# Clean-up of the debug-output path in the two-block hybrid kernel: the program signature, the intermediate-tensor copies and the closing wait

A Trainium2 kernel in raw Bass, reviewed for correctness before it was run.

## The reference

~~~python
import jax, jax.numpy as jnp
from jax import lax
import numpy as np
import jax
import jax.numpy as jnp
D_MODEL = 2048
BATCH = 1
SEQ = 256
DEPTH = 1
N_META = 16
SB_HEADS = 8
SB_HEAD_DIM = D_MODEL // 16
SB_WIDTH = SB_HEADS * SB_HEAD_DIM
POOL_WINDOWS = (2, 4, 8, 16)
POOL_GROUPS = len(POOL_WINDOWS)
POOL_WIDTH = D_MODEL // 2
POOL_GROUP_DIM = POOL_WIDTH // POOL_GROUPS
Q_BLOCK = 128
RMS_EPS = 1e-6
IN_SIZES = (SB_WIDTH, SB_WIDTH, SB_WIDTH, SB_WIDTH, POOL_WIDTH, POOL_WIDTH, D_MODEL, D_MODEL)
IN_COLS = sum(IN_SIZES)
def rmsnorm(x, gain):
    xf = x.astype(jnp.float32)
    y = xf * lax.rsqrt(jnp.mean(xf * xf, axis=-1, keepdims=True) + RMS_EPS)
    return (y * gain.astype(jnp.float32)).astype(x.dtype)
def stick_breaking_block(q_blk, k_pre, v_pre, q0):
    nq = q_blk.shape[1]
    nk = k_pre.shape[1]
    z = jnp.einsum('bqhd,bkhd->bhqk', q_blk.astype(jnp.float32), k_pre.astype(jnp.float32)) * (SB_HEAD_DIM ** -0.5)
    qpos = q0 + jnp.arange(nq)
    kpos = jnp.arange(nk)
    causal = kpos[None, :] < qpos[:, None]
    log_1m_beta = jnp.where(causal, jax.nn.log_sigmoid(-z), 0.0)
    between = lax.cumsum(log_1m_beta, axis=3, reverse=True) - log_1m_beta
    a = jnp.where(causal, jnp.exp(jax.nn.log_sigmoid(z) + between), 0.0)
    o = jnp.einsum('bhqk,bkhd->bqhd', a, v_pre.astype(jnp.float32))
    return o
def stick_breaking_attention(q, k, v):
    L = q.shape[1]
    bounds = [(0, N_META)] + [(s, min(s + Q_BLOCK, L)) for s in range(N_META, L, Q_BLOCK)]
    outs = [stick_breaking_block(q[:, s:e], k[:, :e], v[:, :e], s) for (s, e) in bounds]
    return jnp.concatenate(outs, axis=1)
def multiscale_pool(u):
    L = u.shape[1]
    wmax = max(POOL_WINDOWS)
    c = jnp.cumsum(jnp.pad(u, ((0, 0), (wmax, 0), (0, 0))), axis=1)
    steps = jnp.arange(1, L + 1, dtype=jnp.float32)[None, :, None]
    outs = []
    for g, w in enumerate(POOL_WINDOWS):
        sl = slice(g * POOL_GROUP_DIM, (g + 1) * POOL_GROUP_DIM)
        win_sum = c[:, wmax:, sl] - c[:, wmax - w:wmax - w + L, sl]
        cnt = jnp.minimum(steps, float(w))
        outs.append(win_sum / cnt - u[:, :, sl])
    return jnp.stack(outs, axis=2)
def hybrid_layer(x, gain, w_in, pool_w, pool_scale, w_attn_up, w_pool_up, w_out):
    B, L, _ = x.shape
    h = rmsnorm(x, gain)
    zin = h @ w_in.astype(h.dtype)
    cuts = np.cumsum(IN_SIZES)[:-1].tolist()
    q, k, v, g_attn, u, g_pool, m_attn, m_pool = jnp.split(zin, cuts, axis=-1)
    q = q.reshape(B, L, SB_HEADS, SB_HEAD_DIM)
    k = k.reshape(B, L, SB_HEADS, SB_HEAD_DIM)
    v = v.reshape(B, L, SB_HEADS, SB_HEAD_DIM)
    o_attn = stick_breaking_attention(q, k, v).reshape(B, L, SB_WIDTH)
    o_attn = (o_attn * jax.nn.silu(g_attn.astype(jnp.float32))).astype(x.dtype)
    y_attn = o_attn @ w_attn_up.astype(x.dtype)
    pooled = multiscale_pool(u.astype(jnp.float32))
    mixed = jnp.einsum('blgc,gcd->blgd', pooled, pool_w.astype(jnp.float32)).reshape(B, L, POOL_WIDTH)
    o_pool = (mixed * pool_scale.astype(jnp.float32) * jax.nn.silu(g_pool.astype(jnp.float32))).astype(x.dtype)
    y_pool = o_pool @ w_pool_up.astype(x.dtype)
    merged = jax.nn.sigmoid(m_attn) * y_attn + jax.nn.sigmoid(m_pool) * y_pool
    return x + merged @ w_out.astype(x.dtype)
def first_inputs(seed: int = 0) -> dict:
    key = jax.random.key(seed)
    ks = jax.random.split(key, 10)
    f32 = jnp.float32
    x = jax.random.normal(ks[0], (BATCH, SEQ, D_MODEL), f32)
    meta_tokens = jax.random.normal(ks[1], (N_META, D_MODEL), f32)
    norm_gain = 1.0 + 0.02 * jax.random.normal(ks[2], (DEPTH, D_MODEL), f32)
    w_in = jax.random.normal(ks[3], (DEPTH, D_MODEL, IN_COLS), f32) * D_MODEL ** -0.5
    pool_w = jax.random.normal(ks[4], (DEPTH, POOL_GROUPS, POOL_GROUP_DIM, POOL_GROUP_DIM), f32) * POOL_GROUP_DIM ** -0.5
    pool_scale = 1.0 + 0.1 * jax.random.normal(ks[5], (DEPTH, POOL_WIDTH), f32)
    w_attn_up = jax.random.normal(ks[6], (DEPTH, SB_WIDTH, D_MODEL), f32) * SB_WIDTH ** -0.5
    w_pool_up = jax.random.normal(ks[7], (DEPTH, POOL_WIDTH, D_MODEL), f32) * POOL_WIDTH ** -0.5
    w_out = jax.random.normal(ks[8], (DEPTH, D_MODEL, D_MODEL), f32) * D_MODEL ** -0.5
    final_gain = 1.0 + 0.02 * jax.random.normal(ks[9], (D_MODEL,), f32)
    return {"x": x, "meta_tokens": meta_tokens, "norm_gain": norm_gain, "w_in": w_in,
            "pool_w": pool_w, "pool_scale": pool_scale, "w_attn_up": w_attn_up,
            "w_pool_up": w_pool_up, "w_out": w_out, "final_gain": final_gain}
def first_block(x, meta_tokens, norm_gain, w_in, pool_w, pool_scale, w_attn_up, w_pool_up, w_out, final_gain):
    B = x.shape[0]
    meta = jnp.broadcast_to(meta_tokens.astype(x.dtype)[None], (B, N_META, x.shape[2]))
    hs = jnp.concatenate([meta, x], axis=1)
    for layer in range(DEPTH):
        hs = hybrid_layer(hs, norm_gain[layer], w_in[layer], pool_w[layer], pool_scale[layer],
                          w_attn_up[layer], w_pool_up[layer], w_out[layer])
    return rmsnorm(hs, final_gain)[:, N_META:]
CHUNK = 64
RET_HEADS = 8
RET_DK = D_MODEL // 16
RET_DV = D_MODEL // RET_HEADS
GDN_HEADS = 16
GDN_DK = D_MODEL // GDN_HEADS
GDN_DV = D_MODEL // GDN_HEADS
CONV_K = 4
XATTN_HEADS = 4
XATTN_DH = D_MODEL // XATTN_HEADS
MEM_TOKENS = 256
D_FF = 4 * D_MODEL
ROPE_THETA = 10000.0
NORM_EPS = 1e-6
GDN_QKV = 2 * GDN_HEADS * GDN_DK + GDN_HEADS * GDN_DV
IN_SPLITS = (RET_HEADS * RET_DK, RET_HEADS * RET_DK, RET_HEADS * RET_DV, RET_HEADS * RET_DV,
             GDN_QKV, GDN_HEADS, GDN_HEADS, GDN_HEADS * GDN_DV, D_MODEL, D_MODEL)
IN_WIDTH = sum(IN_SPLITS)
def rms_norm(x, g):
    xf = x.astype(jnp.float32)
    y = xf * lax.rsqrt(jnp.mean(xf * xf, axis=-1, keepdims=True) + NORM_EPS)
    return (y * g.astype(jnp.float32)).astype(x.dtype)
def l2_normalize(t):
    return t * lax.rsqrt(jnp.sum(t * t, axis=-1, keepdims=True) + 1e-6)
def rope(t, positions):
    d = t.shape[-1]
    inv_freq = 1.0 / (ROPE_THETA ** (jnp.arange(0, d, 2, dtype=jnp.float32) / d))
    ang = positions.astype(jnp.float32)[..., None] * inv_freq
    cos = jnp.cos(ang)[:, :, None, :]
    sin = jnp.sin(ang)[:, :, None, :]
    t1, t2 = t[..., : d // 2], t[..., d // 2:]
    return jnp.concatenate([t1 * cos - t2 * sin, t1 * sin + t2 * cos], axis=-1)
def to_chunks(t):
    b, s, h, d = t.shape
    return t.reshape(b, s // CHUNK, CHUNK, h, d).transpose(1, 0, 3, 2, 4)
def from_chunks(t):
    n, b, h, c, d = t.shape
    return t.transpose(1, 0, 3, 2, 4).reshape(b, n * c, h, d)
def causal_conv(t, w):
    c = t.shape[-1]
    return lax.conv_general_dilated(
        t, w.astype(t.dtype)[:, None, :], window_strides=(1,),
        padding=[(CONV_K - 1, 0)], dimension_numbers=("NWC", "WIO", "NWC"),
        feature_group_count=c)
def retention_chunked(q, k, v):
    b, _, h, dk = q.shape
    dv = v.shape[-1]
    idx = jnp.arange(CHUNK, dtype=jnp.float32)
    log_gamma = jnp.log1p(-jnp.exp2(-5.0 - jnp.arange(RET_HEADS, dtype=jnp.float32)))
    intra_decay = jnp.exp(log_gamma[:, None, None] * jnp.abs(idx[:, None] - idx[None, :]))
    q_decay = jnp.exp(log_gamma[:, None] * (idx + 1.0))[:, :, None]
    k_decay = jnp.exp(log_gamma[:, None] * (CHUNK - 1.0 - idx))[:, :, None]
    chunk_decay = jnp.exp(log_gamma * CHUNK)[:, None, None]
    def step(state, xs):
        q_i, k_i, v_i = xs
        scores = jnp.einsum("bhid,bhjd->bhij", q_i, k_i) * intra_decay
        o = (jnp.einsum("bhij,bhje->bhie", scores, v_i)
             + jnp.einsum("bhid,bhde->bhie", q_i * q_decay, state))
        state = state * chunk_decay + jnp.einsum("bhjd,bhje->bhde", k_i * k_decay, v_i)
        return state, o
    s0 = jnp.zeros((b, h, dk, dv), jnp.float32)
    _, o = lax.scan(step, s0, (to_chunks(q), to_chunks(k), to_chunks(v)))
    return from_chunks(o)
def gated_delta_chunked(q, k, v, g, beta):
    b, _, h, dk = q.shape
    dv = v.shape[-1]
    qc, kc, vc = to_chunks(q), to_chunks(k), to_chunks(v)
    gc = to_chunks(g[..., None])[..., 0]
    bc = to_chunks(beta[..., None])
    cum_g = jnp.cumsum(gc, axis=-1)
    causal = jnp.tril(jnp.ones((CHUNK, CHUNK), dtype=bool))
    strict = jnp.tril(jnp.ones((CHUNK, CHUNK), dtype=bool), -1)
    decay = jnp.exp(jnp.where(causal, cum_g[..., :, None] - cum_g[..., None, :], -jnp.inf))
    kb = kc * bc
    eye = jnp.eye(CHUNK, dtype=jnp.float32)
    m = jnp.where(strict, jnp.einsum("nbhid,nbhjd->nbhij", kb, kc) * decay, 0.0)
    t = lax.linalg.triangular_solve(eye + m, jnp.broadcast_to(eye, m.shape),
                                    left_side=True, lower=True, unit_diagonal=True)
    u = t @ (vc * bc)
    w = t @ (kb * jnp.exp(cum_g)[..., None])
    qk = jnp.einsum("nbhid,nbhjd->nbhij", qc, kc) * decay
    def step(state, xs):
        q_i, k_i, u_i, w_i, g_i, qk_i = xs
        v_new = u_i - w_i @ state
        o = (q_i * jnp.exp(g_i)[..., None]) @ state + qk_i @ v_new
        g_last = g_i[..., -1:]
        state = (state * jnp.exp(g_last)[..., None]
                 + jnp.einsum("bhcd,bhce->bhde", k_i * jnp.exp(g_last - g_i)[..., None], v_new))
        return state, o
    s0 = jnp.zeros((b, h, dk, dv), jnp.float32)
    _, o = lax.scan(step, s0, (qc, kc, u, w, cum_g, qk))
    return from_chunks(o)
def hybrid_mixer(h, positions, w_in, conv_w, a_log, dt_bias, ret_gn_g, gdn_norm_g, w_out):
    f32 = jnp.float32
    b, s, _ = h.shape
    proj = h @ w_in
    (rq, rk, rv, rg, gqkv, ga, gb, gz, gate_a, gate_b) = jnp.split(
        proj, np.cumsum(IN_SPLITS)[:-1].tolist(), axis=-1)
    rq = rope(rq.astype(f32).reshape(b, s, RET_HEADS, RET_DK), positions)
    rk = rope(rk.astype(f32).reshape(b, s, RET_HEADS, RET_DK), positions) * (RET_DK ** -0.5)
    rv = rv.astype(f32).reshape(b, s, RET_HEADS, RET_DV)
    yr = retention_chunked(rq, rk, rv)
    mu = jnp.mean(yr, axis=-1, keepdims=True)
    var = jnp.mean(jnp.square(yr - mu), axis=-1, keepdims=True)
    yr = (yr - mu) * lax.rsqrt(var + 1e-5) * ret_gn_g.astype(f32).reshape(RET_HEADS, RET_DV)
    yr = jax.nn.silu(rg.astype(f32)) * yr.reshape(b, s, RET_HEADS * RET_DV)
    gqkv = jax.nn.silu(causal_conv(gqkv, conv_w)).astype(f32)
    gq, gk, gv = jnp.split(gqkv, [GDN_HEADS * GDN_DK, 2 * GDN_HEADS * GDN_DK], axis=-1)
    gq = l2_normalize(gq.reshape(b, s, GDN_HEADS, GDN_DK)) * (GDN_DK ** -0.5)
    gk = l2_normalize(gk.reshape(b, s, GDN_HEADS, GDN_DK))
    gv = gv.reshape(b, s, GDN_HEADS, GDN_DV)
    beta = jax.nn.sigmoid(gb.astype(f32))
    log_a = -jnp.exp(a_log.astype(f32)) * jax.nn.softplus(ga.astype(f32) + dt_bias.astype(f32))
    yg = gated_delta_chunked(gq, gk, gv, log_a, beta)
    yg = yg * lax.rsqrt(jnp.mean(yg * yg, axis=-1, keepdims=True) + NORM_EPS) * gdn_norm_g.astype(f32)
    yg = jax.nn.silu(gz.astype(f32)) * yg.reshape(b, s, GDN_HEADS * GDN_DV)
    merged = jax.nn.sigmoid(gate_a.astype(f32)) * yr + jax.nn.sigmoid(gate_b.astype(f32)) * yg
    return merged.astype(h.dtype) @ w_out
def cross_attention(h, mem_n, w_q, w_kv, w_o):
    f32 = jnp.float32
    b, s, _ = h.shape
    q = (h @ w_q).reshape(b, s, XATTN_HEADS, XATTN_DH).astype(f32)
    k, v = jnp.split(mem_n @ w_kv, 2, axis=-1)
    k = k.reshape(b, -1, XATTN_HEADS, XATTN_DH).astype(f32)
    v = v.reshape(b, -1, XATTN_HEADS, XATTN_DH).astype(f32)
    scores = jnp.einsum("bshd,bmhd->bhsm", q, k) * (XATTN_DH ** -0.5)
    p = jax.nn.softmax(scores, axis=-1)
    o = jnp.einsum("bhsm,bmhd->bshd", p, v).reshape(b, s, D_MODEL).astype(h.dtype)
    return o @ w_o
def second_inputs(seed: int = 0) -> dict:
    key = jax.random.key(seed)
    ks = jax.random.split(key, 24)
    f32 = jnp.float32
    def dense(k, shape, fan_in):
        return jax.random.normal(k, shape, f32) * (fan_in ** -0.5)
    def gain(k, shape):
        return 1.0 + 0.02 * jax.random.normal(k, shape, f32)
    dt = jnp.exp(jax.random.uniform(ks[5], (DEPTH, GDN_HEADS), f32)
                 * (jnp.log(0.1) - jnp.log(0.001)) + jnp.log(0.001))
    return {
        "x": jax.random.normal(ks[0], (BATCH, SEQ, D_MODEL), f32),
        "mem": jax.random.normal(ks[1], (BATCH, MEM_TOKENS, D_MODEL), f32),
        "positions": jnp.broadcast_to(jnp.arange(SEQ, dtype=jnp.int32), (BATCH, SEQ)),
        "norm_mix_g": gain(ks[2], (DEPTH, D_MODEL)),
        "w_in": dense(ks[3], (DEPTH, D_MODEL, IN_WIDTH), D_MODEL),
        "conv_w": dense(ks[4], (DEPTH, CONV_K, GDN_QKV), CONV_K),
        "gdn_a_log": jnp.log(jax.random.uniform(ks[6], (DEPTH, GDN_HEADS), f32, 1.0, 16.0)),
        "gdn_dt_bias": dt + jnp.log(-jnp.expm1(-dt)),
        "ret_gn_g": gain(ks[7], (DEPTH, RET_HEADS * RET_DV)),
        "gdn_norm_g": gain(ks[8], (DEPTH, GDN_DV)),
        "w_out": dense(ks[9], (DEPTH, D_MODEL, D_MODEL), D_MODEL),
        "norm_x_g": gain(ks[10], (DEPTH, D_MODEL)),
        "norm_mem_g": gain(ks[11], (DEPTH, D_MODEL)),
        "w_xq": dense(ks[12], (DEPTH, D_MODEL, D_MODEL), D_MODEL),
        "w_xkv": dense(ks[13], (DEPTH, D_MODEL, 2 * D_MODEL), D_MODEL),
        "w_xo": dense(ks[14], (DEPTH, D_MODEL, D_MODEL), D_MODEL),
        "norm_ffn_g": gain(ks[15], (DEPTH, D_MODEL)),
        "w_ff1": dense(ks[16], (DEPTH, D_MODEL, D_FF), D_MODEL),
        "w_ff2": dense(ks[17], (DEPTH, D_FF, D_MODEL), D_FF),
        "norm_final_g": gain(ks[18], (D_MODEL,)),
    }
def second_block(x, mem, positions, norm_mix_g, w_in, conv_w, gdn_a_log, gdn_dt_bias,
              ret_gn_g, gdn_norm_g, w_out, norm_x_g, norm_mem_g, w_xq, w_xkv, w_xo,
              norm_ffn_g, w_ff1, w_ff2, norm_final_g):
    for l in range(DEPTH):
        h = rms_norm(x, norm_mix_g[l])
        x = x + hybrid_mixer(h, positions, w_in[l], conv_w[l], gdn_a_log[l], gdn_dt_bias[l],
                             ret_gn_g[l], gdn_norm_g[l], w_out[l])
        h = rms_norm(x, norm_x_g[l])
        mem_n = rms_norm(mem, norm_mem_g[l])
        x = x + cross_attention(h, mem_n, w_xq[l], w_xkv[l], w_xo[l])
        h = rms_norm(x, norm_ffn_g[l])
        x = x + jnp.square(jax.nn.relu(h @ w_ff1[l])) @ w_ff2[l]
    return rms_norm(x, norm_final_g)
def setup_inputs(seed=0):
    out = dict(first_inputs(seed))
    for name, value in second_inputs(seed + 1).items():
        if name != "x":
            out[name + "_2"] = value
    return out
def reference(
    x, meta_tokens, norm_gain, w_in, pool_w, pool_scale, w_attn_up, w_pool_up, w_out,
    final_gain, mem_2, positions_2, norm_mix_g_2, w_in_2, conv_w_2, gdn_a_log_2, gdn_dt_bias_2,
    ret_gn_g_2, gdn_norm_g_2, w_out_2, norm_x_g_2, norm_mem_g_2, w_xq_2, w_xkv_2, w_xo_2,
    norm_ffn_g_2, w_ff1_2, w_ff2_2, norm_final_g_2,
):
    x = first_block(
        x, meta_tokens, norm_gain, w_in, pool_w, pool_scale, w_attn_up, w_pool_up, w_out,
        final_gain,
    )
    return second_block(
        x, mem_2, positions_2, norm_mix_g_2, w_in_2, conv_w_2, gdn_a_log_2, gdn_dt_bias_2,
        ret_gn_g_2, gdn_norm_g_2, w_out_2, norm_x_g_2, norm_mem_g_2, w_xq_2, w_xkv_2, w_xo_2,
        norm_ffn_g_2, w_ff1_2, w_ff2_2, norm_final_g_2,
    )
_drawn_inputs = setup_inputs
def setup_inputs(seed=0):
    import zlib
    import numpy as np
    out = dict(_drawn_inputs(seed))
    spreads = {}
    factors = {'norm_gain': 4.155,
     'norm_mix_g_2': 3.348,
     'ret_gn_g_2': 8.0,
     'gdn_norm_g_2': 8.0,
     'norm_x_g_2': 8.0,
     'norm_mem_g_2': 8.0,
     'norm_ffn_g_2': 13.912,
     'norm_final_g_2': 7.729}
    for name, (base, spread) in spreads.items():
        noise = np.random.default_rng([zlib.crc32(name.encode()), seed]).standard_normal(out[name].shape)
        drawn = base * np.exp(spread * noise) if base else spread * noise
        out[name] = jnp.asarray(drawn.astype(out[name].dtype))
    for name, factor in factors.items():
        out[name] = (out[name] * factor).astype(out[name].dtype)
    return out
~~~

## The kernel before

This version passed the check below.

Parts that the change does not touch are left out, as marked.

~~~python
import numpy as np
import concourse.bass as bass
from concourse import mybir
ALU = mybir.AluOpType
ACT = mybir.ActivationFunctionType
F32 = mybir.dt.float32
F32R = mybir.dt.float32r
I32 = mybir.dt.int32
P = 128
D = 2048
NT = 16
T = 256
META = 16
L = T + META
UNIT = 2048
PI = float(np.pi)
def pairs():
    out = []
    def add(tag, i, src, c0, nu=2, r0=0, kt=8, nc=256):
        out.append((tag, i, src, r0, c0, nu, kt, nc))
    for j in range(4):
        add("u", j, "w_in", 4096 + 256 * j)
# ... lines 23 to 69 left out
VEC = {}
for _name, _n in (("norm_gain", 16), ("final_gain", 16), ("norm_mix_g_2", 16), ("norm_x_g_2", 16),
                  ("norm_mem_g_2", 16), ("norm_ffn_g_2", 16), ("norm_final_g_2", 16), ("pool_scale", 8),
                  ("ret_gn_g_2", 16), ("gdn_norm_g_2", 1), ("conv_w_2", 192), ("dt", 16), ("alog", 16)):
    VEC[_name] = (sum(n for _, n in VEC.values()), _n)
NVEC = sum(n for _, n in VEC.values())
CON = {}
for _name, _n in (("ident", 128), ("ones", 128), ("nones", 128), ("ntri", 128), ("ltc", 128), ("su", 128),
                  ("strict", 128), ("rot", 128), ("eye", 64), ("m1", 64), ("m2", 64), ("m4", 64), ("m8", 64),
                  ("m16", 64), ("m32", 64), ("invf", 1), ("eps6", 1), ("eps5", 1), ("eps12", 1)):
    CON[_name] = (sum(n for _, n in CON.values()), _n)
NCON = sum(n for _, n in CON.values())
def constants():
    c = np.zeros((P, NCON), np.float32)
    p = np.arange(P)[:, None]
    f = np.arange(P)[None, :]
    same = (p // 64) == (f // 64)
    tab = {
        "ident": p == f, "ones": np.ones((P, P)), "nones": -np.ones((P, P)), "ntri": -1.0 * (p >= f),
        "ltc": (p <= f) & same, "su": (p > f) & same, "strict": (f < p) & same,
        "eye": p % 64 == f[:, 0:64], "rot": 1.0 * (p == f - 64) - 1.0 * (p == f + 64),
        "invf": (1.0 / (np.float32(10000.0) ** (np.arange(0, 128, 2, dtype=np.float32) / np.float32(128))))[
            np.arange(P) % 64][:, None],
        "eps6": np.full((P, 1), 1e-6), "eps5": np.full((P, 1), 1e-5), "eps12": np.full((P, 1), 1e-12),
    }
    for d in (1, 2, 4, 8, 16, 32):
        r, g = p % 64, f[:, 0:64]
        tab[f"m{d}"] = -1.0 * ((r // (2 * d) == g // (2 * d)) & (g % (2 * d) >= d) & (r % (2 * d) < d))
    for name, v in tab.items():
        o, n = CON[name]
        c[:, o:o + n] = v
    lg = np.log1p(-np.exp2(-5.0 - np.arange(8)))
    dec = np.zeros((P, 8, 384), np.float32)
    n = np.arange(256)
    for mt in range(2):
        m = mt * 128 + np.arange(128)
        w = np.exp(lg[None, :, None] * np.abs(n[None, None, :] - m[:, None, None]))
        w = w * ((m[:, None, None] // 64) <= (n[None, None, :] // 64))
        if mt == 0:
            dec[:, :, 0:256] = w
        else:
            dec[:, :, 256:384] = w[:, :, 128:256]
    return c, dec.reshape(P, 8 * 384)
def program(nc, A, dbg=None):
    PE, AC, DV, PO, SP = "tensor", "scalar", "vector", "gpsimd", "sync"
    queue = {e: [] for e in (PE, AC, DV, PO, SP)}
    count = {}
    seen = {e: {} for e in queue}
    sems = {}
    def sem(name):
        if name not in sems:
            sems[name] = nc.alloc_semaphore("s_" + name)
            count[name] = 0
        return sems[name]
    for e in (PE, AC, DV, PO):
        sem(e)
    def flat(ts):
        for t in ts:
            if t is None:
                continue
            if isinstance(t, list):
                yield from flat(t)
            else:
                yield t
    def wait(e, ts):
        for name, v in flat(ts):
            if seen[e].get(name, 0) < v:
                seen[e][name] = v
                queue[e].append(lambda q, s=sems[name], v=v: q.wait_ge(s, v))
    def op(e, ts, f, inc=True):
        wait(e, ts)
        if not inc:
            queue[e].append(f)
            return None
        count[e] += 1
        queue[e].append(lambda q, s=sems[e]: f(q).then_inc(s, 1))
        return (e, count[e])
    def dma(e, ts, name, out, in_):
        s = sem(name)
        wait(e, ts)
        count[name] += 16
        queue[e].append(lambda q: q.dma_start(out, in_).then_inc(s, 16))
        return (name, count[name])
    def now():
        return [(e, count[e]) for e in (PE, AC, DV, PO) if count[e]]
    base = (nc.sbuf_base + 63) // 64 * 64
# ... lines 156 to 169 left out
    RAW, SPL = 3, 3
# ... lines 171 to 175 left out
    X, _ = fixed([P, NT, T], F32, "X")
    con, con_off = fixed([P, NCON], F32, "con")
    vec, _ = fixed([P, NVEC], F32, "vec")
    NTMP = 4
# ... lines 180 to 198 left out
    bank = [nc.alloc_psum_tensor(f"bank{i}", [P, 512], F32) for i in range(8)]
    bfree = [None] * 8
    turn = {"main": 0, "side": 0, "tmp": 0}
    MAIN, SIDE = [0, 1, 2, 3], [4, 5, 6, 7]
# ... lines 203 to 210 left out
            if b not in held:
                return b
    tfree = [None] * NTMP
    kept = set()
    def tmp(keep=False):
        while True:
            turn["tmp"] += 1
            i = turn["tmp"] % NTMP
            if i not in kept:
                break
        if keep:
            kept.add(i)
            assert len(kept) < NTMP
        return i, tmps[i]
    def give(i, t):
        kept.discard(i)
        tfree[i] = t
    def C(name):
        o, n = CON[name]
        return con[:, o:o + n]
    def V(name, i, n=1):
        o = VEC[name][0]
        return vec[:, o + i:o + i + n]
    def act(ts, out, in_, func, **kw):
        return op(AC, ts, lambda q: q.activation(out, in_, func, **kw))
    def tt(ts, out, a, b, o):
        return op(DV, ts, lambda q: q.tensor_tensor(out, a, b, o))
    def ts_(ts, out, a, s1, s2, o0, o1=None):
        if o1 is None:
            return op(DV, ts, lambda q: q.tensor_scalar(out, a, s1, None, o0))
        return op(DV, ts, lambda q: q.tensor_scalar(out, a, s1, s2, o0, o1))
    def stt(ts, out, a, s, b, o0, o1):
        return op(DV, ts, lambda q: q.scalar_tensor_tensor(out=out, in0=a, scalar=s, in1=b, op0=o0, op1=o1))
    def cp(ts, out, a):
        return op(DV, ts, lambda q: q.tensor_copy(out, a))
    def mm(ts, out, lhsT, rhs, start=True, stop=True, last=False):
        return op(PE, ts, lambda q: q.matmul(out, lhsT, rhs, start=start, stop=stop, skip_group_check=True), inc=last)
    def tr(ts, out, in_, ident=None, last=False):
        return op(PE, ts, lambda q: q.transpose(out, in_, C("ident") if ident is None else ident), inc=last)
    def split(ts, hi, lo, src):
        a = act(ts, hi, src, ACT.Copy)
        return tt([a], lo, src, hi.bitcast(F32), ALU.subtract)
    dumps = []
    def dump(name, ap):
        if dbg and name in dbg:
            dumps.append(dma(SP, now(), "dbg_" + name, dbg[name], ap))
    units = []
    for pi, (tag, idx, src, r0, c0, nu, kt, ncol) in enumerate(pairs()):
        for k in range(nu):
            units.append((pi, k, kt, ncol))
    state = {"dma": 0, "hi": 0, "lo": 0, "next": 0}
    loaded, hi_done, lo_done, used = {}, {}, {}, {}
    def load_to(n):
        while state["dma"] < min(n, len(units)):
            j = state["dma"]
            state["dma"] += 1
            _, _, kt, ncol = units[j]
            w = kt * ncol
            if j == 0:
                loaded[j] = [dma(SP, [], f"first{k}", raw[0][:, c], A["wall"][0, :, c]) for k, c in enumerate(halves(0))]
            else:
                t = dma(SP, [lo_done.get(j - RAW)], f"raw{j % RAW}", raw[j % RAW][:, 0:w], A["wall"][j, :, 0:w])
                loaded[j] = [t, t]
    def halves(j):
        _, _, kt, ncol = units[j]
        w = kt * ncol // 2
        return [slice(0, w), slice(w, 2 * w)]
    def hi_to(n):
        while state["hi"] < min(n, len(units)):
            j = state["hi"]
            state["hi"] += 1
            load_to(j + 1)
            hi_done[j] = [act([loaded[j][k], used.get(j - SPL)], whi[j % SPL][:, c], raw[j % RAW][:, c], ACT.Copy)
                          for k, c in enumerate(halves(j))]
    def lo_to(n):
        while state["lo"] < min(n, 2 * len(units)):
            j, k = divmod(state["lo"], 2)
            state["lo"] += 1
            hi_to(j + 1)
            c = halves(j)[k]
            t = tt([hi_done[j][k], loaded[j][k]], wlo[j % SPL][:, c], raw[j % RAW][:, c], whi[j % SPL][:, c].bitcast(F32), ALU.subtract)
            lo_done.setdefault(j, []).append(t)
            if k == 1:
                load_to(j + 1 + RAW)
    def split_to(n):
        lo_to(2 * n)
    gens = []
    def slot():
# ... lines 299 to 309 left out
    def pair(kind, tag, H, evac):
# ... lines 311 to 315 left out
        for k in range(nu):
# ... lines 317 to 323 left out
            for i in range(kt):
                w0 = [free, hi_done[j][2 * i // kt], lo_done[j][2 * i // kt]]
                for m in range(1 if kind == "G" else 2):
                    hh, hl, tok = H(k * kt + i)
                    assert tok, (tag, k, i)
                    first = k == 0 and i == 0 and (m == 0 or kind == "W")
                    end_ = k == nu - 1 and i == kt - 1
                    if kind == "G":
                        out = bank[bs[0]][0:ncol, 0:T]
# ... lines 333 to 342 left out
                    for x, (a, b) in enumerate(mul):
                        last = (m == 1 or kind == "G") and i == kt - 1 and x == 2
                        t_ = mm([w0, tok], out, a, b, start=first and x == 0, stop=end_ and x == 2, last=last)
                if (j, i) in hooks:
                    hooks[j, i]()
# ... lines 348 to 356 left out
            slot()
            if not (lazy[0] and k == nu - 1):
                lo_to(2 * (j + SPL))
    lazy = [False]
# ... lines 361 to 428 left out
    def gained(k, n, src, gain, ts):
        hi, lo = Ahi[:, k * n:(k + 1) * n], Alo[:, k * n:(k + 1) * n]
        a = act([ts, t_vec], hi, src, ACT.Copy, scale=gain)
        atok[k] = stt([a], lo, src, gain, hi.bitcast(F32), ALU.mult, ALU.subtract)
    t_vec = dma(AC, [], "vec", vec[:, :], A["vec"])
    ar = Arena(arena0)
    q0 = ar.off
    qT = ar.get([P, 8, T])
    kT = ar.get([P, 8 * L + 112])
    v = ar.get([P, 3, 1024])
    Macc = ar.get([P, NT, T])
    Macc_end = ar.off
    spb = [ar.get([P, 416]) for _ in range(2)]
# ... lines 442 to 454 left out
    def load_hs(i, j):
        return dma(SP, [], f"hs{i}", hs[:, i:j, :], A["hsT"][:, i:j, :])
    t_hs = [load_hs(0, 2)]
    load_to(1)
# ... lines 459 to 461 left out
    t_hs = [t_hs[n] for n in [0] * 2 + [1] * 4 + [2] * 4 + [3] * 6]
    t_con = dma(SP, [], "con", con[:, :], A["con"])
    load_to(3)
    t_pw, t_x = [], []
    def load_rest():
        t_pw.append(dma(SP, [], "pw", poolw[:, :, :], A["poolw"]))
        t_x.append(dma(SP, [], "x", X[:, :, :], A["xT"]))
    for k in range(NT):
        gained(k, L, hs[:, k, :], V("norm_gain", k), [t_hs[k]])
# ... lines 471 to 482 left out
    last = tt([last], acc0[:, 0:L], acc0[:, 0:L], acc0[:, L:2 * L], ALU.add)
    hs_done = now()
    def first_factor():
        b = side()
# ... lines 487 to 495 left out
    def first():
        t_r0.append(first_factor())
        t_first.extend(hs_done + now())
    t_first = []
    hooks[1, 6] = first
# ... lines 501 to 544 left out
    def g_mix():
        for g in range(4):
            b = side()
            for m in range(2):
                for k in range(2):
                    t = mm([bfree[b], t_pw, pooltok[2 * g + k]], bank[b][:, m * T:(m + 1) * T],
                           poolw[:, 2 * g + k, m * 128:(m + 1) * 128], pooled[:, 2 * g + k, :],
                           start=m == 0 and k == 0, stop=k == 1, last=k == 1)
            i, x = tmp()
            for m in range(2):
# ... lines 555 to 558 left out
            yield
        mixdone.extend(now())
    mixdone = []
    gens.append(g_mix())
# ... lines 563 to 600 left out
    COLS = [(0, 256, 0), (256, 400, 112), (400, 416, 240)]
# ... lines 602 to 661 left out
    SIDE.append(3)
    v_done = now()
    gens.append(g_heads())
    sg = {}
# ... lines 666 to 671 left out
    def M2(j):
        return Macc[:, 2 * j:2 * j + 2, :].rearrange("p a b -> p (a b)")
    def ev_pu(bs, t, j):
        i, g = sg[0]
# ... lines 676 to 681 left out
    drain()
    t_pu = now()
    def ev_ga(bs, t, j):
        i, x = tmp()
# ... lines 686 to 713 left out
    def ev_res(norm):
        def f(bs, t, j):
# ... lines 716 to 718 left out
            if norm is not None:
                late.append(j)
                if 1 < len(late) and j < 7:
                    k = late.pop(0)
                    norm.j = k
# ... lines 724 to 749 left out
    ST = ar.get([P, 2, 384])
# ... lines 751 to 762 left out
    nn = ar.get([P, T])
    t_bar = now()
    t_pos = dma(PO, t_bar, "pos", pi32[:, :], A["pos"])
    t_dec = dma(PO, t_bar, "dec", dec[:, :, :].rearrange("p a b -> p (a b)"), A["dec"])
    accm = ar.get([P, 512])
    Mm = ar.get([P, NT, T])
# ... lines 769 to 772 left out
    rb2 = rs2.unsqueeze(1).broadcast_to([P, 2, T])
    t_mem = dma(PO, now(), "mem", Mm[:, :, :], A["memT"])
    nm = Norm(accm, now())
    trig = {}
    def g_trig():
# ... lines 778 to 780 left out
        MAGIC = 12582912.0
# ... lines 782 to 789 left out
        PI_IN = 3.1415925
# ... lines 791 to 800 left out
    gens.append(g_trig())
    t_g12 = tt([t_vec, now()], g12[:, :], V("final_gain", 0, 16), V("norm_mix_g_2", 0, 16), ALU.mult)
    n1, n2 = Norm(acc[0], now()), Norm(acc[1], now())
    class Both:
        def add(self, src, ts):
# ... lines 806 to 815 left out
            k = late.pop(0)
            norm.j = k
            norm.add(X2(k), xtok[k])
    for j in range(8):
        lazy[0] = j == 7
        pair("T", "wo", HA("t"), ev_res(both))
        lazy[0] = False
        if j < 4:
            for m in range(2):
                nm.add(Mm[:, 4 * j + 2 * m:4 * j + 2 * m + 2, :].rearrange("p a b -> p (a b)"), t_mem)
        if j == 4:
            nm.fold()
            gens.append(g_mem())
    drain()
    t_bar = now()
    a_read = [(PE, count[PE])]
    for k in range(NT):
        gained(k, T, X[:, k, :], g12[:, k:k + 1], [xtok[k // 2], t_g12, a_read])
        if k == 3:
            flush(both)
    def g_factors():
        yield
        yield
        for n in (n2, n1):
            n.fold()
        n2.tok = stt([n1.tok, n2.tok], acc[1][:, 0:T], acc[0][:, 0:T], 1e-6, acc[1][:, 0:T], ALU.mult, ALU.add)
        b = side()
        t2 = n2.sums(bank[b][:, 0:T], bfree[b])
        t2 = act([t2], rs2, bank[b][:, 0:T], ACT.Ln, scale=1.0 / D, bias=C("eps12"))
        t2 = act([t2], rs2, rs2, ACT.Exp, scale=-0.5)
        bfree[b] = precise([t2, t2], rs2, bank[b][:, 0:T], 1.0 / D, 1e-12, acc[1][:, T:2 * T])
        fac["mix"] = bfree[b][1]
        yield
        fac["tok"] = n2.by_token(ftok[:, :], 1e-12, [], gtm[:, 0, 0:2])
        yield
        t_r = n1.finish(rs[:, :], [])
        rprev["yn"] = now()
        for k in range(NT):
            xtok[k // 2] = stt([atok[k], t_r], X[:, k, :], X[:, k, :], V("final_gain", k), rs[:, :], ALU.mult, ALU.mult)
            if k % 2 == 1:
                yield
        rprev["ST"] = xtok[7]
        dump("x1", X[:, :, :])
    rprev = {"rr": None, "ST": None, "yn": None}
    gens.append(g_factors())
    Macc = Macc2
    gt = {}
    def ev_gab(bs, t, j):
        i, x = tmp(True)
        a = tt([t, tfree[i], fac["mix"]], x[0:32, 0:T], bs[0][0:32, 0:T], rs2[0:32, :], ALU.mult)
        gens.append(g_gab(i, x, a))
        return a
    def g_gab(i, x, a):
        yield
        s = side()
        for k in range(2):
            t = tr([a, bfree[s], t_con], bank[s][:, 32 * k:32 * (k + 1)], x[0:32, k * 128:(k + 1) * 128], C("ident")[0:32, 0:32], last=k == 1)
        give(i, t)
        b = bank[s][:, 0:64].rearrange("p (t c) -> p t c", t=2)
        o = VEC["dt"][0]
        dtb = vec[:, o:o + 16].unsqueeze(1).broadcast_to([P, 2, 16])
        a1 = tt([t, t_bar, t_vec], gtm[:, :, :], b[:, :, 0:16], dtb, ALU.add)
        a2 = act([t, t_bar, a1], beta[:, :, :], b[:, :, 16:32], ACT.Sigmoid)
        a3 = act([a1], gtm2[:, :, :], gtm[:, :, :], ACT.Abs)
        a3 = act([a3], gtm2[:, :, :], gtm2[:, :, :], ACT.Exp, scale=-1.0)
        a3 = act([a3], gtm2[:, :, :], gtm2[:, :, :], ACT.Ln, bias=1.0)
        a4 = act([t_vec, t_bar], ea[:, :], V("alog", 0, 16), ACT.Exp)
        a5 = stt([a3], gtm[:, :, :], gtm[:, :, :], 0.0, gtm2[:, :, :], ALU.max, ALU.add)
        gt["la"] = stt([a5, a4], la[:, :, :], gtm[:, :, :], -1.0, ea[:, :].unsqueeze(1).broadcast_to([P, 2, 16]),
                       ALU.mult, ALU.mult)
        gt["beta"] = a2
        bfree[s] = [a1, a2]
        yield
        yield
        yield
        yield
        s = side()
        for k in range(2):
            mm([gt["la"], bfree[s], t_con], bank[s][:, k * 16:(k + 1) * 16], C("ltc"), la[:, k, :])
            t = mm([], bank[s][:, 32 + k * 16:32 + (k + 1) * 16], C("su"), la[:, k, :], last=k == 1)
        c = bank[s][:, 0:32].rearrange("p (t c) -> p t c", t=2)
        x1 = act([t], cum[:, :, :], c, ACT.Copy)
        x2 = act([t], e2[:, :, :], bank[s][:, 32:64].rearrange("p (t c) -> p t c", t=2), ACT.Exp)
        x3 = act([x1], bg[:, :, :], cum[:, :, :], ACT.Exp)
        x4 = tt([x3, gt["beta"]], bg[:, :, :], bg[:, :, :], beta[:, :, :], ALU.mult)
        bfree[s] = x2
        gt["cum"], gt["e2"], gt["bg"] = x1, x2, x4
        yield
    rtok = {}
# ... lines 905 to 936 left out
    def g_ret(h):
# ... lines 938 to 940 left out
        for n in range(2):
# ... lines 942 to 944 left out
            i, x = tmp()
            x3 = x[:, :].rearrange("p (a b) -> p a b", a=2)
            a1 = tt([t, trig["sin"], tfree[i]], x3, bank[b][:, :].rearrange("p (a b) -> p a b", a=2), s2, ALU.mult)
            bfree[b] = a1
            a2 = tt([rtok[n, h], trig["cos"], rprev["rr"], t_bar], rr[n][:, :, :], src[:, :, :], c2, ALU.mult)
            rfree[n, h] = [a2, t]
            a3 = tt([a1, a2], rr[n][:, :, :], rr[n][:, :, :], x3, ALU.add)
            tfree[i] = a3
            rt.append(a3)
# ... lines 954 to 965 left out
        V_ = rv[h % 2]
# ... lines 967 to 996 left out
        for e in range(2):
            b = side()
            for d in range(2):
                for n in range(2):
                    t = tr([ys, bfree[b], t_con], bank[b][:, d * T + n * 128:d * T + (n + 1) * 128],
                           yn[:, 2 * e + n, d * 128:(d + 1) * 128], last=d == 1 and n == 1)
            for d in range(2):
                k = 4 * h + 2 * e + d
                m = stt([t, rtok["g", h, e]], Macc[:, k, :], bank[b][:, d * T:(d + 1) * T], V("ret_gn_g_2", k),
                        Gt[h % 2][:, 2 * e + d, :], ALU.mult, ALU.mult)
            bfree[b] = m
# ... lines 1008 to 1010 left out
        yield
    for h in range(4):
        half[0] = h == 0
        pair("T", "rq", HA("t"), ev_rqk(0))
        half[0] = False
        pair("T", "rk", HA("t"), ev_rqk(1))
        for i in range(2):
            pair("N", "rv", HA("t"), ev_rv)
        for i in range(2):
            pair("T", "rg", HA("t"), ev_rg)
        for i in range(2):
            pair("T", "gta", HA("t"), ev_gta)
    ar = Arena(mark)
    kpos, vpos = [], []
    def block(where, shape=(P, 4, 128)):
        where.append(ar.off)
        return ar.get(list(shape))
    cst = block(kpos, (P, 2, T + 3))
    cacc = block(kpos, (P, 2, T))
    qkv = [block(kpos) for _ in range(3)]
    dM, dU, ecr = [block(kpos) for _ in range(3)]
    set0 = [block(vpos) for _ in range(6)]
    gz = [block(vpos, (P, 2, T))]
    kbg = block(vpos)
    set1_at = ar.off
    set1 = [ar.get([P, 4, 128]) for _ in range(6)]
    kd, vb, qg, qkt, Mn, TT_ = [list(x) for x in zip(set0, set1)]
    rest_at = ar.off
    Tn = ar.get([P, 4, 128])
    Cm = ar.get([P, 4, 64])
    Tc = ar.get([P, 4, 64])
    HALF = [slice(0, 64), slice(64, 128)]
    ob = ar.get([P, 2, T])
    gz.append(ar.get([P, 2, T]))
    elast = [ar.get([P, 4, 2]) for _ in range(2)]
    vn = place(Ahi_off + 4 * NT * T, [P, 2, 128])
    S = place(Alo_off + 4 * NT * T, [P, 2, 128])
    cacc_r = place(kpos[1], [P, 512], F32R)
    ones_r = place(con_off + 4 * CON["su"][0], [P, P], F32R)
    t_z = []
    gd = {}
    gfree = {}
    cn = [0]
    def f2(x):
        return x[:, :, :].rearrange("p a b -> p (a b)")
    def bc(name):
        return C(name).unsqueeze(1).broadcast_to([P, 4, CON[name][1]])
    def ev_conv(n):
        def f(bs, t, h):
            nonlocal t_bar
            if not t_z:
                drain()
                dump("yr", Macc[:, :, :])
                t_bar = now()
                t_z.append(op(PO, [t_bar], lambda q: q.memset(cst[:, :, 0:3], 0.0)))
                for z in TT_:
                    t_z.append(op(PO, [t_bar], lambda q, z=z: q.memset(z[:, :, :], 0.0)))
                t_z.append(act([t_bar, t_con], ones_r[:, :], C("ones"), ACT.Copy))
            a = tt([t, gfree.get("cst"), t_z, t_bar], cst[:, :, 3:T + 3], two(bs[0][:, :]), rb2, ALU.mult)
            gens.append(g_conv(n, h, a))
            return a
        return f
    def g_conv(n, h, a):
        o = VEC["conv_w_2"][0] + (16 * n + 2 * h) * 4
        y = []
        for m in range(2):
            w = lambda k: vec[:, o + 4 * m + k:o + 4 * m + k + 1]
            b = ts_([a, gfree.get("cacc"), t_vec], cacc[:, m, :], cst[:, m, 0:T], w(0), None, ALU.mult)
            for k in range(1, 4):
                b = stt([b], cacc[:, m, :], cst[:, m, k:T + k], w(k), cacc[:, m, :], ALU.mult, ALU.add)
            y.append(b)
            if m == 0:
                yield
        gfree["cst"] = b
        j, s = tmp(True)
        sgm = act([y, tfree[j]], s[:, :], f2(cacc), ACT.Sigmoid)
        yield
        if n == 2:
            z = tt([sgm, y, gfree.get(("qkv", 2))], f2(qkv[2]), f2(cacc), s[:, :], ALU.mult)
            gd["v", h] = z
            give(j, z)
            gfree["cacc"] = z
            gens.append(g_gdn(h))
            return
        x = f2(qkv[n])
        z = tt([sgm, y, gfree.get(("qkv", n))], x, f2(cacc), s[:, :], ALU.mult)
        sq = act([z], s[:, :], x, ACT.Square)
        hi = act([sq], cacc_r[:, :], s[:, :], ACT.Copy)
        yield
        lo = tt([hi, sq], tmps_r[j][:, :], s[:, :], cacc_r[:, :].bitcast(F32), ALU.subtract)
        yield
        b = side()
        mm([hi, t_z, bfree[b]], bank[b][:, :], ones_r[:, :], cacc_r[:, :], start=True, stop=False)
        t = mm([lo], bank[b][:, :], ones_r[:, :], tmps_r[j][:, :], start=False, stop=True, last=True)
        gfree["cacc"] = t
# ... lines 1106 to 1282 left out
    def M2b(j):
        return Macc[:, 2 * j:2 * j + 2, :].rearrange("p a b -> p (a b)")
    for h in range(8):
        pair("T", "dq", HA("t"), ev_conv(0))
# ... lines 1287 to 1294 left out
        if h == 7:
            mblk = [place(kpos[n], [P, 512]) for n in (0, 1, 5, 6, 3, 4, 2, 7)]
            kfree = ["cst", "cacc", "dM", "dU", ("qkv", 1), ("qkv", 2), ("qkv", 0), "ecr"]
            def load_mem(n):
                return dma(SP, [gfree[kfree[n]]], f"mb{n}", mblk[n][:, :], A["memT"][:, 2 * n:2 * n + 2, :].rearrange("p a b -> p (a b)"))
            t_mb = [load_mem(n) for n in range(2)]
            b_mem = side()
            held.add(b_mem)
            t_rmem = mm([t_diag, bfree[b_mem]], bank[b_mem][:, 0:T], C("ones"), diag[:, 0:T], last=True)
            give(i_diag, t_rmem)
        lazy[0] = h == 7
        pair("T", "gtb", HA("t"), ev_gtb)
        lazy[0] = False
    h_read = [(PE, count[PE])]
    vpc = [place(o, [P, 2, 256]) for o in vpos]
    t_mb += [load_mem(n) for n in range(2, 8)]
    kpc = mblk
    def apply(src, toks, r, t_r, gain, ts, hq):
        free = [None] * len(hq)
        pend = []
        def low():
            j, h, a = pend.pop(0)
            lo = Alo[:, 2 * j * T:2 * (j + 1) * T]
            atok[2 * j] = atok[2 * j + 1] = free[j % len(hq)] = tt([a], lo, h, Ahi[:, 2 * j * T:2 * (j + 1) * T].bitcast(F32), ALU.subtract)
        for j in range(8):
            h = hq[j % len(hq)]
            a = []
            for m in range(2):
                a.append(stt([t_r, toks[j], free[j % len(hq)], ts], h[:, m * T:(m + 1) * T], src(2 * j + m), gain(2 * j + m),
                             r, ALU.mult, ALU.mult))
            pend.append((j, h[:, :], act([a, ts], Ahi[:, 2 * j * T:2 * (j + 1) * T], h[:, :], ACT.Copy)))
            if j:
                low()
        low()
    apply(lambda k: mblk[k // 2][:, (k % 2) * T:(k % 2 + 1) * T], [[t_mb[j], t_rmem] for j in range(8)], bank[b_mem][:, 0:T], t_rmem,
          lambda k: V("norm_mem_g_2", k), h_read, mblk)
    mb_read = [atok[2 * j] for j in range(8)]
    held.discard(b_mem)
    bfree[b_mem] = mb_read
    kxt, vxt = [None] * 8, [None] * 8
    def ev_mk(bs, t, j):
        kxt[j] = act([t, mb_read[j]], kpc[j][:, :], bs[0][:, :], ACT.Copy)
        return kxt[j]
    def ev_mv(bs, t, j):
        free = gfree["set", 6] if j < 6 else gfree["gz", 6] if j == 6 else gfree["kbg"]
        vxt[j] = act([t, free], vpc[j][:, :, :], bs[0][:, :].rearrange("p (t c) -> p t c", t=2), ACT.Copy)
        return vxt[j]
    for j in range(8):
        pair("T", "mk", HA("t"), ev_mk)
    drain()
    half[0] = False
    dump("merged", Macc[:, :, :])
    for j in range(8):
        pair("N", "mv", HA("t"), ev_mv)
    h_read = [(PE, count[PE])]
    for j in range(8):
        to_A(2 * j, M2b(j), [macc[j], h_read])
    t_bar = now()
    ar = Arena(rest_at)
    hq = [ar.get([P, 512]) for _ in range(2)]
    acc = ar.get([P, 512])
    rs = ar.get([P, T])
    mx = ar.get([P, 2])
    sm = ar.get([P, 2])
    ar = Arena(set1_at)
    qx = [ar.get([P, 4, T]) for _ in range(2)]
    pxs = ar.get([P, 2, T])
    pT = ar.get([P, 2, T])
    assert ar.off <= rest_at
    Mx = place(boff, [P, NT, T])
    norm = Norm(acc, t_bar)
    for j in range(8):
        lazy[0] = j == 7
        pair("T", "wo2", HA("t"), ev_res(norm))
    lazy[0] = False
    dump("x2", X[:, :, :])
    a_read = [(PE, count[PE])]
    for k in range(NT):
        gained(k, T, X[:, k, :], V("norm_x_g_2", k), [xtok[k // 2], a_read])
        if k == 3:
            flush(norm)
    mem_read = t_bar
    def g_finish(norm, ts):
        yield
        yield
        norm.fold()
        fac["r"] = norm.finish(rs[:, :], ts)
        yield
    gens.append(g_finish(norm, t_bar))
    xread[:] = [[atok[2 * j], atok[2 * j + 1]] for j in range(8)]
    rb = rs[:, :].unsqueeze(1).broadcast_to([P, 2, T])
    qxt = {}
    xf = {}
    def ev_xq(bs, t, j):
        h, s = j // 2, j % 2
        qxt[j] = tt([t, fac["r"], t_bar, xf.get(("q", h - 2))], qx[h % 2][:, 2 * s:2 * s + 2, :], two(bs[0][:, :]), rb, ALU.mult)
        if s == 1:
            gens.append(g_x(h))
        return qxt[j]
    SC = float(512 ** -0.5)
    xo_t = [None] * 8
    def g_x(h):
        yield
        b = side()
        for n in range(2):
            for k in range(4):
                t = mm([qxt[2 * h], qxt[2 * h + 1], kxt[2 * h], kxt[2 * h + 1], bfree[b]], bank[b][:, n * T:(n + 1) * T],
                       qx[h % 2][:, k, n * 128:(n + 1) * 128], kpc[2 * h + k // 2][:, (k % 2) * T:(k % 2 + 1) * T], start=k == 0, stop=k == 3, last=k == 3)
        xf["q", h] = t
        s3 = bank[b][:, :].rearrange("p (n m) -> p n m", n=2)
        a = op(DV, [t, t_bar, xf.get("mx")], lambda q: q.reduce_max(mx[:, :], s3, mybir.AxisListType.X))
        a = ts_([a], mx[:, :], mx[:, :], -SC, None, ALU.mult)
        for n in range(2):
            p = act([a, xf.get("p"), xf.get("sm"), t_bar], pxs[:, n, :], s3[:, n, :], ACT.Exp, bias=mx[:, n:n + 1], scale=SC,
                    accum_out=sm[:, n:n + 1])
        bfree[b] = p
        xf["mx"] = p
        r = op(DV, [p], lambda q: q.reciprocal(sm[:, :], sm[:, :]))
# ... lines 1413 to 1415 left out
        yield
        if h < 3:
            yield
        b = side()
        for mt in range(2):
            for n in range(2):
                t = tr([p2, bfree[b]], bank[b][:, mt * T + n * 128:mt * T + (n + 1) * 128], pxs[:, n, mt * 128:(mt + 1) * 128],
                       last=mt == 1 and n == 1)
        xf["p"] = t
        c = cp([t, xf.get("pT"), t_bar], pT[:, :, :].rearrange("p a b -> p (a b)"), bank[b][:, :])
        bfree[b] = c
        yield
        for d in range(2):
            b = side()
            for e in range(2):
                k = 2 * d + e
                for mt in range(2):
                    t = mm([c, bfree[b], vxt[2 * h], vxt[2 * h + 1]], bank[b][:, e * T:(e + 1) * T],
                           vpc[2 * h + k // 2][:, mt, (k % 2) * 128:(k % 2 + 1) * 128], pT[:, mt, :], start=mt == 0, stop=mt == 1, last=mt == 1)
            xo_t[2 * h + d] = cp([t, mem_read], Mx[:, 4 * h + 2 * d:4 * h + 2 * d + 2, :].rearrange("p a b -> p (a b)"), bank[b][:, :])
            bfree[b] = xo_t[2 * h + d]
        xf["pT"] = t
        if h == 3:
            for j in (6, 7):
                to_A(2 * j, Mx2(j), [xo_t[j], a_read])
        yield
    def Mx2(j):
        return Mx[:, 2 * j:2 * j + 2, :].rearrange("p a b -> p (a b)")
    half[0] = True
    for j in range(8):
        pair("T", "xq", HA("t"), ev_xq)
        if j == 5:
            norm = Norm(acc, now())
    a_read = [(PE, count[PE])]
    atok[12:16] = [None] * 4
    for j in range(6):
        to_A(2 * j, Mx2(j), [xo_t[j], a_read])
    for j in range(8):
        lazy[0] = j == 7
        pair("T", "xo", HA("t"), ev_res(norm))
    lazy[0] = False
    half[0] = False
    dump("x3", X[:, :, :])
    a_read = [(PE, count[PE])]
    for k in range(NT):
        gained(k, T, X[:, k, :], V("norm_ffn_g_2", k), [xtok[k // 2], a_read])
        if k == 3:
            flush(norm)
    gens.append(g_finish(norm, now()))
    xread[:] = [[atok[2 * j], atok[2 * j + 1]] for j in range(8)]
    b_read = [None]
    def ev_f1(bs, t, i):
        j, x = tmp()
        a = stt([t, tfree[j], fac["r"]], two(x[:, :]), two(bs[0][:, :]), 0.0, rb, ALU.max, ALU.mult)
        b = act([a], x[:, :], x[:, :], ACT.Square)
        tfree[j] = to_B(2 * i[1], x[:, :], [b, b_read[0] or fac["r"]])
        return a
    norm = Norm(place(kpos[0], [P, 512]), now())
    for b in range(8):
        for j in range(4):
            half[0] = b == 0 and j == 0
            pair("T", "f1", HA("t"), ev_f1)
        half[0] = False
        for j in range(8):
            pair("T", "f2", HB, ev_res(norm if b == 7 else None))
        b_read[0] = now()
    flush(norm)
    norm.fold()
    t_r = norm.finish(rs[:, :], now())
    outs = []
    for j in range(8):
        for m in range(2):
            k = 2 * j + m
            t = stt([t_r, xtok[j]], Mx[:, k, :], X[:, k, :], V("norm_final_g_2", k), rs[:, :], ALU.mult, ALU.mult)
        if j % 2 == 1:
            outs.append(dma(SP, [t], "out", A["out"][:, 2 * j - 2:2 * j + 2, :], Mx[:, 2 * j - 2:2 * j + 2, :]))
    wait(SP, [outs[-1], dumps])
    assert state["next"] == len(units) and pos[0] == len(order)
    with nc.Block() as block:
        @block.tensor
        def _(q):
            for f in queue[PE]:
                f(q)
        @block.scalar
        def _(q):
            for f in queue[AC]:
                f(q)
        @block.vector
        def _(q):
            for f in queue[DV]:
                f(q)
        @block.gpsimd
        def _(q):
            for f in queue[PO]:
                f(q)
        @block.sync
        def _(q):
            for f in queue[SP]:
                f(q)
def feature_major(a):
    n, d = a.shape
    return np.ascontiguousarray(a.reshape(n, d // P, P).transpose(2, 1, 0))
def columns(a):
    return a.reshape(-1, P).T
def layout(inputs):
    g = {k: np.asarray(v) for k, v in inputs.items()}
    order = pairs()
    wall = np.zeros((sum(p[5] for p in order), P, UNIT), np.float32)
    n = 0
    for tag, idx, src, r0, c0, nu, kt, ncol in order:
        w = g[src][0]
        for k in range(nu):
            r = r0 + k * kt * P
            wall[n, :, 0:kt * ncol] = w[r:r + kt * P, c0:c0 + ncol].reshape(kt, P, ncol).transpose(1, 0, 2).reshape(P, kt * ncol)
            n += 1
    vec = np.zeros((P, NVEC), np.float32)
    def put(name, v):
        o, m = VEC[name]
        vec[:, o:o + m] = v
# ... lines 1535 to 1547 left out
def kernel(**inputs):
# ... lines 1549 to 1552 left out
    A = {k: nc.dram_tensor(f"in_{k}", a.shape, mybir.dt.from_np(a.dtype), kind="ExternalInput").ap() for k, a in arrays.items()}
    A["out"] = nc.dram_tensor("out_0", (P, NT, T), F32, kind="ExternalOutput").ap()
    program(nc, A)
    r = run(nc, [{f"in_{k}": a for k, a in arrays.items()}], core_ids=[0])
    got = r.results[0]["out_0"]
    return np.ascontiguousarray(got.transpose(2, 1, 0).reshape(1, T, D))
~~~

## The change

The kernel runs both blocks as one hand-synchronised program, with per-engine queues and token-based semaphore waits. An optional debug path could copy intermediate tensors such as the residual stream, the retention output and the merged mixer output to DRAM. This revision retires that path, drops its parameter from `program`, removes an unused counter and lets the closing wait depend on the output transfer alone. The instruction stream of a normal run is meant to stay as it was.

~~~diff
--- before.py
+++ after.py
@@ -109,9 +109,9 @@
             dec[:, :, 0:256] = w
         else:
             dec[:, :, 256:384] = w[:, :, 128:256]
     return c, dec.reshape(P, 8 * 384)
-def program(nc, A, dbg=None):
+def program(nc, A):
     PE, AC, DV, PO, SP = "tensor", "scalar", "vector", "gpsimd", "sync"
     queue = {e: [] for e in (PE, AC, DV, PO, SP)}
     count = {}
     seen = {e: {} for e in queue}
@@ -249,12 +249,8 @@
         return op(PE, ts, lambda q: q.transpose(out, in_, C("ident") if ident is None else ident), inc=last)
     def split(ts, hi, lo, src):
         a = act(ts, hi, src, ACT.Copy)
         return tt([a], lo, src, hi.bitcast(F32), ALU.subtract)
-    dumps = []
-    def dump(name, ap):
-        if dbg and name in dbg:
-            dumps.append(dma(SP, now(), "dbg_" + name, dbg[name], ap))
     units = []
     for pi, (tag, idx, src, r0, c0, nu, kt, ncol) in enumerate(pairs()):
         for k in range(nu):
             units.append((pi, k, kt, ncol))
@@ -854,9 +850,8 @@
             xtok[k // 2] = stt([atok[k], t_r], X[:, k, :], X[:, k, :], V("final_gain", k), rs[:, :], ALU.mult, ALU.mult)
             if k % 2 == 1:
                 yield
         rprev["ST"] = xtok[7]
-        dump("x1", X[:, :, :])
     rprev = {"rr": None, "ST": None, "yn": None}
     gens.append(g_factors())
     Macc = Macc2
     gt = {}
@@ -1049,9 +1044,8 @@
     ones_r = place(con_off + 4 * CON["su"][0], [P, P], F32R)
     t_z = []
     gd = {}
     gfree = {}
-    cn = [0]
     def f2(x):
         return x[:, :, :].rearrange("p a b -> p (a b)")
     def bc(name):
         return C(name).unsqueeze(1).broadcast_to([P, 4, CON[name][1]])
@@ -1059,9 +1053,8 @@
         def f(bs, t, h):
             nonlocal t_bar
             if not t_z:
                 drain()
-                dump("yr", Macc[:, :, :])
                 t_bar = now()
                 t_z.append(op(PO, [t_bar], lambda q: q.memset(cst[:, :, 0:3], 0.0)))
                 for z in TT_:
                     t_z.append(op(PO, [t_bar], lambda q, z=z: q.memset(z[:, :, :], 0.0)))
@@ -1342,9 +1335,8 @@
     for j in range(8):
         pair("T", "mk", HA("t"), ev_mk)
     drain()
     half[0] = False
-    dump("merged", Macc[:, :, :])
     for j in range(8):
         pair("N", "mv", HA("t"), ev_mv)
     h_read = [(PE, count[PE])]
     for j in range(8):
@@ -1366,9 +1358,8 @@
     for j in range(8):
         lazy[0] = j == 7
         pair("T", "wo2", HA("t"), ev_res(norm))
     lazy[0] = False
-    dump("x2", X[:, :, :])
     a_read = [(PE, count[PE])]
     for k in range(NT):
         gained(k, T, X[:, k, :], V("norm_x_g_2", k), [xtok[k // 2], a_read])
         if k == 3:
@@ -1454,9 +1445,8 @@
         lazy[0] = j == 7
         pair("T", "xo", HA("t"), ev_res(norm))
     lazy[0] = False
     half[0] = False
-    dump("x3", X[:, :, :])
     a_read = [(PE, count[PE])]
     for k in range(NT):
         gained(k, T, X[:, k, :], V("norm_ffn_g_2", k), [xtok[k // 2], a_read])
         if k == 3:
@@ -1488,9 +1478,9 @@
             k = 2 * j + m
             t = stt([t_r, xtok[j]], Mx[:, k, :], X[:, k, :], V("norm_final_g_2", k), rs[:, :], ALU.mult, ALU.mult)
         if j % 2 == 1:
             outs.append(dma(SP, [t], "out", A["out"][:, 2 * j - 2:2 * j + 2, :], Mx[:, 2 * j - 2:2 * j + 2, :]))
-    wait(SP, [outs[-1], dumps])
+    wait(SP, [outs[-1]])
     assert state["next"] == len(units) and pos[0] == len(order)
     with nc.Block() as block:
         @block.tensor
         def _(q):
~~~

## The check

The check is the build for the chip, then a run in the instruction-level simulator with its race detector on. The run must end, and the outputs must be finite and agree with the reference within bounds. The ways it can end:

A. it passes
B. a data race: two accesses to the same memory (SBUF, PSUM or DRAM) that nothing orders, a PSUM bank conflict among them
C. a semaphore race: a wait that different increments can meet, or an increment or clear that is not ordered with a wait and can change what the wait sees
D. deadlock or hang: instructions wait on each other for ever, whether the build finds the cycle, the simulator stops, or the run times out
E. NaN or inf turns up in an output or on the way
F. wrong values: finite, but they differ from the reference by more than the check allows
G. a read of memory that was never written or still holds another tile's data, or an access out of bounds
H. the build refuses the kernel: no space, an operand or instruction that the hardware rules do not allow, or a check of the builder such as low-precision accumulation
I. the chip stops the program with an error

## The review, before the run

The version before passed, so the question is whether the emitted instructions, tokens or semaphores differ, and whether Python still resolves every name.

**Did the removed helper do anything in the checked run?** The body of `dump` was guarded by `if dbg and name in dbg`. The call in `kernel` is `program(nc, A)`, so `dbg` was `None`. The guard stopped before `dma(SP, now(), "dbg_" + name, ...)`. No `dbg_` semaphore was allocated, no `count` entry moved, no `seen[SP]` entry advanced, and `queue[SP]` gained nothing. `now()` is an argument of that inner call, so it was not evaluated; it only reads `count` in any case.

**Could a dump have served as accidental ordering?** A live dump would have put waits on SP and raised `seen[SP]`, which could have hidden a missing wait on later weight loads. With `dbg` unset it never did. Each place where a call disappears keeps its ordering lines:
- In `ev_conv`, `drain()` is still followed by `t_bar = now()`, then by the `memset`s that wait on `t_bar`.
- After `mk`, `drain()` and `half[0] = False` still precede the `mv` pairs.
- After `wo2` and `xo`, `a_read = [(PE, count[PE])]` still precedes the `gained` loop that overwrites `Ahi` and `Alo`.
- In `g_factors`, `rprev["ST"] = xtok[7]` is now the last statement. The function still contains `yield`, so it stays a generator with the same number of steps. The interleaving of side work is unchanged.

**Closing wait.** `wait(SP, [outs[-1], dumps])` becomes `wait(SP, [outs[-1]])`. `flat` yielded nothing from the empty `dumps` list, so both forms emit the same single `wait_ge`. Output DMAs are issued at `j` = 1, 3, 5 and 7, each adding 16 to `out`. The last token is `("out", 64)`, and 64 is reached only when all four have landed. The slices 0:4, 4:8, 8:12 and 12:16 cover all 16 feature tiles. Each DMA waits on the latest Vector token, which counts the earlier writes of its slice too.

**Semaphores and memory.** The names still in use are allocated in the same order. No SBUF or PSUM allocation belonged to the debug path, so every `place`, `fixed` and `Arena` offset stands. Bank rotation (`side()`, `bfree`, `held`) and scratch rotation (`tmp`, `tfree`, `kept`) are not touched. Weight prefetch counts (`load_to`, `hi_to`, `lo_to`) are not touched either, so the closing assert on `state["next"]` and `pos[0]` sees the same values.

**Numerics, shapes, initialisation.** No arithmetic, access pattern or dtype changes. The NaN, stale-read and bounds behaviour is that of the passing version.

**Names left dangling.** This place deserves the least trust, because parts of the body are left out. A surviving `dump(...)`, `dbg`, `dumps` or `cn` there would raise `NameError` while the program is being built. Five calls are removed: `x1`, `yr`, `merged`, `x2` and `x3`. They form a complete series of stage checkpoints, and none remains in the visible code. `cn` was defined beside `gd` and `gfree`, yet the shown part of `g_conv` does not use it; its users, if any, would be in the remainder of the GDN code. A one-element list beside two live dictionaries looks like a leftover counter. Nothing shown passes a third argument to `program`.

Chances: A 96%, B 0.5%, C 0.3%, D 0.4%, E 0.2%, F 0.5%, G 0.3%, H 1.5%, I 0.3%.

Forecast: A

## The result

The version passed the check.

## Which parts matter

Each of these was run through the same check:

- the change without its part at lines 113 to 113 (from `def program(nc, A, dbg=None):`) of the kernel before: passed the check

## Why

The change holds because everything it removes emitted nothing in the checked run.

**The guard.** `dump` acted only under `if dbg and name in dbg`. `kernel` calls `program(nc, A)`, so `dbg` took its default, `None`. The inner `dma(SP, now(), "dbg_" + name, dbg[name], ap)` was never reached. It therefore allocated no semaphore through `sem`, raised no `count`, set no entry in `seen[SP]` and appended nothing to `queue[SP]`. Removing the five calls cannot remove an ordering, because none of them had supplied one.

**The lines beside the calls.** These do carry ordering, and they stay.
- In `ev_conv`, `drain()` is followed by `t_bar = now()`. The `memset` calls on `cst` and `TT_` wait on that value. Losing either line with its neighbour could have let Pool write over blocks still in use.
- After `wo2` and after `xo`, `a_read = [(PE, count[PE])]` still comes before the `gained` loop. That loop rewrites `Ahi` and `Alo`, which the matmuls have just read.
- In `g_factors`, `rprev["ST"] = xtok[7]` remains, and the generator has the same `yield` steps as before.

**The closing wait.** `flat` descends into lists, skips `None` and passes other values on. The empty `dumps` list yielded nothing, so `wait(SP, [outs[-1], dumps])` and `wait(SP, [outs[-1]])` produce the same single wait.

Transfers are issued at `j` = 1, 3, 5 and 7, each adding 16 to the semaphore named `out`. The last token is therefore `("out", 64)`, the sum of all four. Waiting on `outs[0]` instead would have meant a wait for 16, which partial completions of several transfers could meet; the Trainium skill's page "DMA: Bandwidth & Descriptors" warns of this for transfers that share a semaphore.

Dropping the brackets as well would have failed in Python. `flat(outs[-1])` would walk the tuple and hand `"out"` to `for name, v`, which cannot unpack three characters into two names. Neither slip was run.

**Names.** `dump`, `dumps`, `dbg` and `cn` are resolved while `program` builds its queues. A surviving use on an executed path would have raised an error at that point. The version passed, so no path taken in that build refers to a removed name.

**The run with a part left out.** Keeping `def program(nc, A, dbg=None):` while making the other edits also passed. So the other edits do not need the parameter removed. The reverse does not hold by the code: with `dump` and its calls kept, `if dbg` would have no name to resolve. That nothing executed in the shortened body uses `dbg` is shown by the full change, which passed without the parameter.

**What is not settled.** The queues of the two versions were not printed or compared, so their equality is read from the code. No run sets `dbg`, so nothing shows whether the debug path worked or would have changed timing. A caller elsewhere that passes `dbg` would now fail, and none is shown.

## On a chip

By the code, this version issues the same instructions as the one before, so the edit itself should add no new question for a chip. Nothing shown is a run on a chip for either version, so whatever a simulator pass left open for the earlier one remains open here.

## The review in hindsight

The forecast of A was right. The deciding step was tying the guard `if dbg and name in dbg` to the call `program(nc, A)`, then following it into the bookkeeping: no semaphore, no `count`, no `seen[SP]` and no queue entry. That turned a search for lost ordering into a comparison of two equal instruction streams.

The review also asked whether a removed copy could have acted as accidental ordering, and checked that `drain()`, `t_bar = now()` and `a_read` survive at each site. It confirmed the end of the program with numbers: four transfers of 16 against a wait for 64.

It placed its remaining doubt on dangling names such as `cn` and gave the build letter the largest share after A. For `cn` it had the shown code, which does not use it, and appearance ("looks like a leftover counter"). The passing build is what closes that point for the paths executed. No step in the review turned out to be wrong.

## What to carry to other kernels

When a debug path is removed from a hand-synchronised program, first establish whether it emitted anything in the normal call: a semaphore, a counter step or a queue entry. If it did not, check that the barrier and token lines beside each deleted call are still there, and that every removed name is gone from the paths that run. Where several DMAs share a semaphore, the closing wait must ask for the full total, since the Trainium skill's page "DMA: Bandwidth & Descriptors" says intermediate values do not tell which bytes have landed.
